# A change to a kernel

A Trainium2 kernel in raw Bass. Each change is traced through the code before it is run; then its result is given, and at the end why.

## The inputs

From the reference program:

~~~python
D_MODEL = 1024
BATCH = 1
SEQ = 512
DEPTH = 2
N_MIXERS = 2
EPS = 1e-6
NEG_INF = -1e30
HG_HEADS = 8
HG_DK = 128
HG_DV = D_MODEL // HG_HEADS
HG_CHUNK = 64
NSA_HEADS = 16
NSA_KV = 4
NSA_GROUP = NSA_HEADS // NSA_KV
NSA_HD = D_MODEL // NSA_HEADS
CMP_LEN = 32
CMP_STRIDE = 16
SEL_LEN = 64
SEL_TOPK = 16
WINDOW = 512
Q_BLOCK = 32
FORCED_SCORE = 1e4
D_FF = 2816
CONV_W = 3
DEPTH_2 = 1
D_MIX = D_MODEL
ATT_WIDTH = D_MIX // 2
POOL_WIDTH = D_MIX - ATT_WIDTH
HEAD_DIM = 64
N_HEADS = ATT_WIDTH // HEAD_DIM
IDX_HEADS = 4
IDX_DIM = 64
IDX_ROPE_DIM = 32
INDEX_TOPK = 256
POOL_WINDOWS = (2, 4, 8, 16)
N_POOL_GROUPS = len(POOL_WINDOWS)
POOL_CH = POOL_WIDTH // N_POOL_GROUPS
ROPE_THETA = 10000.0
NORM_EPS = 1e-6
Q_BLOCK_2 = 128
IN_SPLITS = (ATT_WIDTH, ATT_WIDTH, ATT_WIDTH, IDX_HEADS * IDX_DIM, IDX_DIM, IDX_HEADS, POOL_WIDTH)
IN_COLS = sum(IN_SPLITS)
_drawn_inputs = setup_inputs
def setup_inputs(seed=0):
    out = dict(first_inputs(seed))
    for name, value in second_inputs(seed + 1).items():
        if name != "x":
            out[name + "_2"] = value
    return out
def setup_inputs(seed=0):
    import zlib
    import numpy as np
    out = dict(_drawn_inputs(seed))
    spreads = {}
    factors = {'norm_mix': 4.153,
     'norm_ffn': 4.608,
     'hg_gnorm': 6.855,
     'nsa_cmp_pe': 4.018,
     'ffn_conv_b': 6.146,
     'ffn1_norm_2': 4.722,
     'mix_norm_2': 4.058,
     'q_norm_2': 8.0,
     'k_norm_2': 8.0,
     'ffn2_norm_2': 7.487,
     'pool_scale_2': 2.713}
    for name, (base, spread) in spreads.items():
        noise = np.random.default_rng([zlib.crc32(name.encode()), seed]).standard_normal(out[name].shape)
        drawn = base * np.exp(spread * noise) if base else spread * noise
        out[name] = __import__('jax').numpy.asarray(drawn.astype(out[name].dtype))
    for name, factor in factors.items():
        out[name] = (out[name] * factor).astype(out[name].dtype)
    return out
~~~

## The kernel

This version passes the check below. Parts that the changes do not touch are left out, as marked.

~~~python
import numpy as np
import concourse.bass as bass
import concourse.mybir as mybir
F32 = mybir.dt.float32
F32R = mybir.dt.float32r
I32 = mybir.dt.int32
ALU = mybir.AluOpType
ACT = mybir.ActivationFunctionType
AX = mybir.AxisListType
P = 128
S = 512
D = 1024
KD = D // P
TT = S // P
FF = 2816
KF = FF // P
# ... lines 17 to 20 left out
FIRST = 5
UP_GROUPS = KF // 2
# ... lines 23 to 26 left out
    cols, at = [], {}
    def put(name, a):
        a = np.asarray(a, np.float32).reshape(P, -1)
        at[name] = (sum(c.shape[1] for c in cols), a.shape[1])
# ... lines 31 to 54 left out
class Signal:
    def __init__(self, nc, name, table, found):
        self.sem, self.name, self.n = nc.alloc_semaphore(name), name, 0
        self.table, self.found = table, found
    def up(self, key, by=1):
        self.n += by
        assert (self.name, key) not in self.found, (self.name, key)
        self.found[self.name, key] = self.n
        return self.sem, by
# ... lines 64 to 67 left out
    def at(self, key):
        if not self.table:
            return self.sem, 1
        return self.sem, self.table[self.name, key]
class Lane:
    def __init__(self, e):
        self.e, self.passed = e, {}
    def wait_ge(self, sem, value):
        if self.passed.get(sem.name, 0) < value:
            self.e.wait_ge(sem, value)
            self.passed[sem.name] = value
# ... lines 79 to 84 left out
w_high small_act x_in h_high squared rstd act_evac hg_placed_act hg_turned_kept
head_rstd dsa_exp dsa_kept_act query_high heads_high index_kept relu
w_low mod_unit_added mod_ready small_vec vec_copied x_new scaled h_low dve_evac hg_placed hg_query hg_state head_scaled
nsa_max nsa_rec nsa_kept_vec pe_kept gates_kept c_hidden_bias c_hidden_out c_key_low c_value_kept c_zero_vec c_add c_max c_fac
# ... lines 89 to 95 stand in the diff
silu hid_high
mod_rows mod_rows_kept squares_by_vector final_step hid_scaled pool_mean
first_copied up_part pool_sum feature_made
""".split()
class Kernel:
    def __init__(self, nc, io, const_at, table):
        self.nc, self.io, self.const_at = nc, io, const_at
        self.found = {}
        sem = lambda name: Signal(nc, name, table, self.found)
# ... lines 105 to 111 stand in the diff
        self.phase_landed = sem("phase_landed")
        self.pe, self.act, self.dve, self.pool, self.sp = (Lane(e) for e in (nc.tensor, nc.scalar, nc.vector, nc.gpsimd, nc.sync))
# ... lines 114 to 131 left out
        self.h_hi, self.h_lo = sb("h_hi", [P, KD, S], F32R), sb("h_lo", [P, KD, S], F32R)
# ... lines 133 to 136 left out
        self.m_raw = [sb(f"m_raw{i}", [P, 1024]) for i in range(2)]
        self.m_acc = sb("m_acc", [P, 5, 1024])
        self.mod, self.cvec = sb("mod", [P, 2, 6, KD]), sb("cvec", [P, KD])
# ... lines 140 to 144 left out
        self.mod_rows = sb("mod_rows", [P, 1024], at=self.h_at)
        self.first = [self.m_raw[0][:, :], self.m_raw[1][:, :]] + [self.m_acc[:, k, :] for k in (2, 3, 4)]
# ... lines 147 to 152 left out
        at = ar + 81920 + 5 * 512
# ... lines 154 to 170 left out
        at = [self.m_at]
# ... lines 172 to 215 left out
        self.features_raw = sb("features_raw", [P, KD, S], at=ar + 28672)
# ... lines 217 to 223 left out
        self.gate_raw = sb("gate_raw", [P, 2, S], at=m + 16384)
        self.gate_buf = sb("gate_buf", [P, 2, S], at=m + 8192)
        self.w_hi.append(sb("w_hi2", [P, 1024], F32R, at=m))
        self.w_lo.append(sb("w_lo2", [P, 1024], F32R, at=m + 4096))
        self.scratch = {}
        for tag, base, sq in (("first", ar + 18432, None), ("hg", ar, None), ("ffn_a", ar, ar + 2 * KF * 2048), ("nsa", ar, None)):
# ... lines 230 to 232 left out
        self.sq_sum = {tag: sb(f"sq_sum_{tag}", [P, S], at=ar + ((2 * KF + 2) * 2048 if tag.startswith("ffn") else 7 * 2048))
                       for tag in POOL_SQUARES}
# ... lines 235 to 239 left out
        self.rstd_of = {s: sb(f"rstd_{s}", [P, S], at=ar + 73792 if s == "ffn_c" else m + 14336) for s in ("ffn_b", "ffn_c", "dsa")}
# ... lines 241 to 250 left out
    def vectors(self):
        io, at, used = self.io, {}, [0] * 4
# ... lines 253 to 264 left out
        for layer in range(2):
# ... lines 266 to 269 left out
        io, self.unit = self.io, {}
        self.units, self.loads, self.load_at, self.slot, self.slot_before, self.raw_before = [], [], {}, [], [], []
# ... lines 272 to 274 left out
        def load(key, pieces, slot=None):
# ... lines 276 to 281 left out
        def unit(width, fast=None, slots=SPL):
# ... lines 283 to 350 left out
    def raw(self, u):
# ... lines 352 to 356 left out
    def moving(self, feature, kt):
        if feature.startswith("t"):
            return self.feat[feature][:, kt, 0, :], self.feat[feature][:, kt, 1, :]
        kt, tok = kt + 4 * (feature[1] == "2"), slice(256 * (feature[2] == "2"), 256 * (feature[2] == "2") + 256)
        return self.h_hi[:, kt, tok], self.h_lo[:, kt, tok]
    def cb_of(self, tag, j):
# ... lines 363 to 376 stand in the diff
PRODUCTS = {"p5": ("s1", "t1", "Y"), "p1": ("a11", "b11", "X"), "p7": ("s3", "t3", "Z"), "p6": ("s2", "t2", "W"),
            "p2": ("a12", "b21", "X"), "p4": ("a22", "t4", "Z"), "p3": ("s4", "b22", "Y")}
# ... lines 379 to 396 left out
    first = 4 * ((g + (tag in ("ffn_c", "ffn_d"))) % 2)
    return range(first, first + 4)
OUT_PAIRS = {"hg": (0, 1, 2, 3), "nsa": (0, 1, 2, 3), "dsa": (2, 3, 0, 1)}
DSA_GROUPS = (("index", 1536, 324), ("k", 512, 512), ("q", 0, 512), ("u", 1860, 512), ("v", 1024, 512))
INDEX, KEYS, QUERIES, POOLED, VALUES = range(5)
# ... lines 402 to 405 left out
def norm_order(tag):
    return list(range(KD)) if tag == "first" else [4 * half + n for half in halves_of(tag) for n in range(4)]
# ... lines 408 to 420 left out
def sync_program(K):
    nc, sp = K.nc, K.sp
    def weights(n):
        key, slot, pieces = K.loads[n]
        raw_free(K, sp, key, K.raw_before[n])
        for kk, cols, src in pieces:
            two = K.w_raw[slot][:, :].rearrange("p (kk c) -> p kk c", kk=4 if type(key) is tuple else 2)
# ... lines 428 to 449 left out
def tensor_program(K):
    tensor_start(K)
    tensor_hgrn_in(K)
    tensor_hgrn_mix(K)
# ... lines 454 to 468 stand in the diff
    tensor_stay_busy(K, 7, 7)
    tensor_ffn(K, "ffn_b")
    tensor_ffn(K, "ffn_c")
    tensor_dsa_in(K)
    tensor_dsa_mix(K)
    tensor_ffn(K, "ffn_d")
def tensor_stay_busy(K, count, bank):
    for _ in range(count):
        K.nc.tensor.matmul(K.ps[:, bank, 0:256], K.ones, K.const[:, :], start=True, stop=True)
def tensor_start(K):
# ... lines 479 to 486 left out
    for kt in range(KD):
# ... lines 488 to 496 left out
    tensor_norm_rest(K, "first", 0)
    pe.wait_ge(*K["vec_copied"].at(3))
    for part in range(2):
        pe.wait_ge(*K["mod_ready"].at(("first", 8 * part + 7)))
        tensor_mod_columns(K, (0, part), part, 4 + part)
        tensor_stay_busy(K, 12 if part == 0 else 5, 7)
def tensor_mod_columns(K, part, slot, bank):
    for n in range(KD):
# ... lines 505 to 511 stand in the diff
                                     K.m_acc[:, slot, half * 512:half * 512 + 512], start=True, stop=True)
    ins.then_inc(*K["mod_rows"].up(layer))
def tensor_mod_turn(K, layer, bank):
    K.pe.wait_ge(*K["mod_rows_kept"].at(layer))
    for n in range(KD):
        ins = K.nc.tensor.transpose(K.ps[:, bank + n // 4, n % 4 * P:(n % 4 + 1) * P], K.mod_rows[:, n * P:(n + 1) * P], K.ident)
    ins.then_inc(*K["mod_summed"].up(("turned", layer)))
def tensor_square_sum(K, tag, kt):
    sq, order = K.scratch[tag][0], norm_order(tag)
    src, start = sq[kt % 2], kt == order[0]
    if tag in POOL_SQUARES and kt == order[3]:
        K.pe.wait_ge(*K["squares_added"].at((tag, 3)))
        src, start = K.sq_sum[tag], True
    else:
        K.pe.wait_ge(*K["squared"].at((tag, kt)))
# ... lines 527 to 529 left out
    for kt in norm_order(tag)[first:]:
# ... lines 531 to 536 left out
        ins = K.nc.tensor.matmul(K.ps[:, bank, :], K.ones, total[:, :], start=True, stop=True)
# ... lines 538 to 541 left out
def tensor_unit_products(K, tag, u, items, done=None, midway=None):
    n = 0
    for at, (out, lhsT, rhs, start, stop) in enumerate(items):
        if midway and 2 * at == len(items):
            midway()
        ins = K.nc.tensor.matmul(out, lhsT, rhs, start=start, stop=stop)
# ... lines 548 to 557 left out
def feature_items(K, u, banks, moving=None, count=KD, by_bank=False, first=0):
# ... lines 559 to 561 left out
    order = [(kk, n) for kk in range(2) for n in range(4)]
    for kk, n in sorted(order, key=lambda o: o[1]) if by_bank else order:
        kt, c, out = 2 * u[1] + kk, kk * 512 + n * P, K.ps[:, banks[n], :]
# ... lines 565 to 567 left out
def token_items(K, u, banks, width, by_bank=False, features=None, count=KD):
# ... lines 569 to 571 left out
    order = [(kk, t) for kk in range(2) for t in range(TT)]
    for kk, t in sorted(order, key=lambda o: o[1]) if by_bank else order:
        kt, w = 2 * u[1] + kk, slice(kk * 512, kk * 512 + width)
# ... lines 575 to 578 left out
def hid_items(K, u, n, banks, by_token, by_bank=False):
    items, pair = [], n % UP_GROUPS
    hi, lo, hid_hi, hid_lo = K.hi(u), K.lo(u), K.ring_hi[n % 2], K.ring_lo[n % 2]
    order = [(kk, t) for kk in range(2) for t in range(4)]
# ... lines 583 to 593 left out
def tensor_first_unit(K, h_tag, u0, banks, width=None):
    hi, lo = K.hi(u0), K.lo(u0)
    K.pe.wait_ge(*K["w_low"].at(u0))
    for kt in range(2):
# ... lines 598 to 613 left out
def tensor_group(K, h_tag, u0, banks, width=None, beside=None, tag=None, midway=None, first=False):
# ... lines 615 to 623 left out
        at = (u0 + u, pairs[u])
# ... lines 625 to 736 left out
        for after, fn in ((2, turn), (3, carry), (5, square_sum), (4, output)):
# ... lines 738 to 741 left out
def hgrn_pair(K, p):
    flat = lambda t: t.rearrange("p a t -> p (a t)")
    two = slice(2 * p, 2 * p + 2)
# ... lines 745 to 748 left out
    tile, at = K.decay_at[m] if m else (K.proj[:, 8:16, :].rearrange("p h t -> p (h t)"), 0)
# ... lines 750 to 756 left out
def tensor_out_proj(K, tag):
    pe = K.pe
    pe.wait_ge(*K["mod_ready"].at("mod05"))
# ... lines 760 to 763 left out
def tensor_out_unit(K, tag, i, u):
    gi, pair = HALVES[i], OUT_PAIRS[tag][u]
    at = K.unit[tag + "_out", gi] + u
    K.pe.wait_ge(*K["h_low"].at((tag + "_out", 2 * pair + 1)))
    K.pe.wait_ge(*w_low(K, at))
    def done(n):
        if i and n and tag not in PLAIN:
# ... lines 771 to 776 stand in the diff
    def beside(u):
        if u == 2:
            tensor_plain_sum(K, before)
    def emptied(g):
        if tag in FAST and g >= PLAIN_GROUPS:
# ... lines 782 to 785 left out
        else:
            pe.wait_ge(*K["hid_gated"].at((tag, g, 1)))
            pe.wait_ge(*K["hid_conv"].at((tag, g, 1, 2)))
    for g in range(PLAIN_GROUPS if tag in FAST else UP_GROUPS):
# ... lines 790 to 793 left out
        tensor_group(K, tag, K.unit[tag, g], up_banks(tag, g), beside=beside if before and g == 0 else None,
                     first=g == 0 and not before)
    if tag in FAST:
        tensor_fast_up(K, tag, emptied)
# ... lines 798 to 805 stand in the diff
            pe.wait_ge(*K["w_low"].at(u))
            def done(n, h=h):
                if h and n and tag == "ffn_a":
                    tensor_square_sum(K, tag, norm_order(tag)[n + 2])
            if tag == "ffn_d" and h:
# ... lines 811 to 815 left out
            elif tag == "ffn_d" and h:
                items = token_items(K, (u, pair), banks, 512, by_bank=final, features=(K.hid_hi, K.hid_lo), count=KF)
            else:
                items = feature_items(K, (u, pair), banks, (K.hid_hi, K.hid_lo), KF, by_bank=final)
            tensor_unit_products(K, (tag, half), u, items, done if final else None)
# ... lines 821 to 831 stand in the diff
def tensor_ffn_banks(K, tag, g):
    pe = K.pe
    if tag in PLAIN_BEFORE:
        before = PLAIN_BEFORE[tag]
        pe.wait_ge(*K["x_new"].at((before, norm_order(before)[4 * g + 3])))
        if g:
            pe.wait_ge(*K["rstd"].at((before, "ln")))
            if before == "ffn_b":
                pe.wait_ge(*K["final_step"].at("squares"))
        return
    before = {"ffn_a": "hg", "ffn_b": "nsa"}[tag]
# ... lines 843 to 849 stand in the diff
    if role == "X" and tag not in PLAIN_BEFORE:
        return K["act_evac"].at((tag, "gate", g))
# ... lines 852 to 869 left out
        for kt in range(4):
# ... lines 871 to 880 left out
        kt, c, out = 2 * u[1] + kk, slice(kk * 512, kk * 512 + 48), K.ps[0:48, 4, :]
# ... lines 882 to 1093 left out
            tensor_plain_sum(K, "ffn_c")
# ... lines 1095 to 1207 left out
        ins = K.nc.tensor.transpose(K.ps[:, n, j * P:(j + 1) * P], K.xT[:, half * 4 + j, t * P:(t + 1) * P], K.ident)
# ... lines 1209 to 1235 left out
    elif fast is not None and fast[2] in WEIGHTS_IN:
# ... lines 1237 to 1246 left out
    for tile, first, n, src in K.vec_at.values():
# ... lines 1248 to 1252 left out
    for kt in range(KD):
# ... lines 1254 to 1263 left out
def scalar_squares(K, tag, first, last):
    sq, order = K.scratch[tag][0], norm_order(tag)
    for n in range(first, last):
        kt = order[n]
# ... lines 1268 to 1282 left out
def scalar_norm_apply(K, tag, h_tag, bias, need=None):
# ... lines 1284 to 1286 left out
    for kt in range(KD):
        act.wait_ge(*K["scaled"].at((tag, kt)))
        hi, t = K.h_hi[:, kt, :], nt[kt % 4][:, :]
        K.nc.scalar.activation(hi, t, ACT.Identity, bias=bias(kt)).then_inc(*K["h_high"].up((h_tag, kt)))
# ... lines 1291 to 1294 left out
def scalar_norm(K, tag, h_tag, bias, need=None):
# ... lines 1296 to 1301 left out
    kt = norm_order(tag)[n]
# ... lines 1303 to 1306 left out
def scalar_plain_square(K, tag, n):
    kt = norm_order(tag)[n]
    K.act.wait_ge(*K["x_new"].at((tag, kt)))
    for s in PLAIN_SUMS[tag]:
# ... lines 1311 to 1314 left out
        K.nc.scalar.activation(K.plain_sq[s][n % 2][:, :], K.xT[:, kt, :], ACT.Square,
                               scale=K.v["final_norm"][:, kt:kt + 1] if s == "final" else 1.0).then_inc(*K["squared"].up((s, n)))
# ... lines 1317 to 1321 left out
    ins = nc.scalar.activation(r, K.ps[:, bank, :], ACT.Ln, bias=K.eps, scale=1.0 / D)
    if tag == "ffn_c":
        ins = nc.scalar.activation(K.token_rstd, K.ps[:, bank + 1, 0:TT], ACT.Ln, bias=K.eps, scale=1.0 / D)
    ins.then_inc(*K["rstd"].up((tag, "ln")))
    act.wait_ge(*K["rstd"].at((tag, "ln")))
    ins = nc.scalar.activation(r, r, ACT.Exp, scale=-0.5)
    if tag == "ffn_c":
        ins = nc.scalar.activation(K.token_rstd, K.token_rstd, ACT.Exp, scale=-0.5)
# ... lines 1330 to 1333 left out
        nc.scalar.activation(r, r, ACT.Ln, bias=K.eps, scale=1.0 / D).then_inc(*K["rstd"].up(("final", "ln")))
        act.wait_ge(*K["rstd"].at(("final", "ln")))
        nc.scalar.activation(r, r, ACT.Exp, scale=-0.5).then_inc(*K["rstd"].up("final"))
# ... lines 1337 to 1377 left out
        nc.scalar.activation(hgrn_tiles(K, h)[2], K.ps[:, 2 + h % 2, :], ACT.Square).then_inc(*K["squared"].up(("head", h)))
# ... lines 1379 to 1384 left out
        nc.scalar.activation(r, r, ACT.Exp, scale=-0.5).then_inc(*K["head_rstd"].up(h))
# ... lines 1386 to 1395 left out
        for after, fn in ((2, keep_turned), (5, rstd), (4, square), (6, high)):
# ... lines 1397 to 1430 left out
    K.nc.scalar.add_instruction(mybir.InstLoadActFuncSet(name=K.nc.get_next_instruction_name(), act_func_set_id=LN_EXP, ins=[], outs=[]))
def scalar_mod_rows(K, layer, bank):
# ... lines 1433 to 1442 stand in the diff
        for kt in range(4 * (u - 2), 4 * (u - 2) + 4):
            K.act.wait_ge(*K["x_new"].at((before, kt)))
            K.nc.scalar.activation(K.features_raw[:, kt, :], K.xT[:, kt, :], ACT.Copy, scale=K.plain_gain[before][:, kt:kt + 1]) \
                .then_inc(*K["h_high"].up((tag, "raw", kt)))
    if u >= 4:
        name = ("t1", "t3", "t2", "t4")[u - 4]
        K.act.wait_ge(*K["feature_made"].at((tag, name)))
        K.nc.scalar.activation(K.feat[name][:, :, 0, :], K.feat_raw[name][:, :, 1, :], ACT.Copy).then_inc(*K["h_high"].up((tag, name)))
def scalar_fast_up(K, tag, conv):
    nc, act, order, first = K.nc, K.act, fast_order(), K.unit[tag, PLAIN_GROUPS, "p5"]
    early = slice(0, 256)
    def first_sum(g):
        return K.ps[:, fast_bank(tag, g, "X"), :].rearrange("p (f t) -> p f t", f=2)
    def gate(g):
        act.wait_ge(*(K["up_part"].at((tag, g, "gate2")) if conv is None else K["hid_conv"].at((tag, g, 1, 2))))
        nc.scalar.activation(K.gate_buf[:, :, :], K.gate_buf[:, :, :], ACT.Silu).then_inc(*K["silu"].up((tag, g)))
    def begin_conv(g):
        wt, bias = K.v[f"conv_w{conv}"].rearrange("p (w k) -> p w k", w=3), K.v[f"conv_b{conv}"]
        act.wait_ge(*K["act_evac"].at((tag, "gate", g)))
        act.wait_ge(*K["up_part"].at((tag, g, "gate1")))
        act.wait_ge(*K["hid_gated"].at((tag, g - 1) if g > PLAIN_GROUPS else (tag, g - 1, 1)))
        for j in range(2):
            f = 2 * g + j
            nc.scalar.activation(K.gate_buf[:, j, :], K.gate_raw[:, j, :], ACT.Identity, bias=bias[:, f:f + 1], scale=wt[:, 2, f:f + 1])                 .then_inc(*K["act_evac"].up((tag, "conv", g, j)))
    for n, (g, product) in enumerate(order):
        if 0 < n < len(order) + SPL - 3:
            scalar_split(K, first + n + 3)
        if product == "p1":
            act.wait_ge(*K["unit_multiplied"].at(first + n))
            if g > PLAIN_GROUPS:
                act.wait_ge(*K["up_part"].at((tag, g - 1, "gate1")))
            nc.scalar.activation(K.u2[:, :, :], first_sum(g), ACT.Copy).then_inc(*K["first_copied"].up((tag, g)))
            if conv is not None and g > PLAIN_GROUPS:
                gate(g - 1)
        elif product == "p2" and conv is not None:
            act.wait_ge(*K["unit_multiplied"].at(first + n))
            if g > PLAIN_GROUPS:
                act.wait_ge(*K["hid_conv"].at((tag, g - 1, 1, 2)))
            nc.scalar.activation(K.gate_raw[:, :, early], first_sum(g), ACT.Copy).then_inc(*K["act_evac"].up((tag, "gate", g)))
        elif product == "p3":
            if conv is None:
                gate(g)
            else:
                begin_conv(g)
        if g == UP_GROUPS - 1 and product in ("p7", "p6"):
            scalar_hid_high(K, tag, int(product == "p6"))
    if conv is not None:
        gate(UP_GROUPS - 1)
def scalar_hid_high(K, tag, n):
    pair, act = n % UP_GROUPS, K.act
    if n < 2:
        act.wait_ge(*K["unit_multiplied"].at(K.unit[tag, UP_GROUPS - 1, ("p5", "p7")[n]]))
    else:
        act.wait_ge(*K["unit_multiplied"].at(K.unit[tag, "down"] + n - 2))
    act.wait_ge(*K["hid_gated"].at((tag, pair, 1) if pair < PLAIN_GROUPS else (tag, pair)))
    K.nc.scalar.activation(K.ring_hi[n % 2][:, :, :], K.hid[:, 2 * pair:2 * pair + 2, :], ACT.Copy).then_inc(*K["hid_high"].up((tag, n)))
def scalar_ffn(K, tag, conv=False):
    nc, act = K.nc, K.act
    for g in range(PLAIN_GROUPS if tag in FAST else UP_GROUPS):
        u0 = K.unit[tag, g]
        for u in range(4):
# ... lines 1504 to 1511 stand in the diff
                scalar_features(K, tag, 4 * g + u)
        act.wait_ge(*K["unit_multiplied"].at(u0 + 3))
        if tag in FAST and g == PLAIN_GROUPS - 1:
            scalar_split(K, u0 + 7)
        for j in range(2):
            act.wait_ge(*(K["hid_conv"].at((tag, g, j, 2)) if conv else K["hid_scaled"].at((tag, g, j))))
            nc.scalar.activation(K.cb_of(tag, j), K.cb_of(tag, j), ACT.Silu).then_inc(*K["silu"].up((tag, g, j)))
        for j in range(0 if tag in FAST else 2):
# ... lines 1520 to 1533 stand in the diff
            if tag in PLAIN:
                scalar_plain_high(K, tag, n - UP_GROUPS)
                scalar_plain_square(K, tag, n - UP_GROUPS)
            else:
                scalar_squares(K, tag, n - UP_GROUPS, n - UP_GROUPS + 1)
# ... lines 1539 to 1554 left out
def scalar_nsa_in(K):
# ... lines 1556 to 1584 left out
    nc.scalar.activation(K.c_sig[:, :, 0:31], K.ps[:, 7, 0:124].rearrange("p (a b) -> p a b", a=4), ACT.Sigmoid,
                         bias=K.c_bias[:, 0:1]).then_inc(*K["c_gate"].up(0))
# ... lines 1587 to 1589 left out
        at, w = ROW_AT[t], (t + 1) * P
        sc, j = K.n_p[u % 3][:, at:at + w], u % 3
        act.wait_ge(*K["nsa_max"].at((u, t)))
        nc.scalar.activation(sc, sc, ACT.Exp, bias=K.n_mx[:, j, t:t + 1], scale=-1.0, accum_out=K.n_rs[:, j, t:t + 1]) \
            .then_inc(*K["nsa_exp"].up((u, t)))
    def keep_turned(u, bank):
        at, w = {4: (0, 512), 6: (1024, 256)}[bank]
# ... lines 1597 to 1648 left out
def scalar_dsa_in(K):
# ... lines 1650 to 1673 left out
        nc.scalar.activation(ss, ss, ACT.Ln, bias=K.eps, scale=1.0 / 64).then_inc(*K["head_rstd"].up(("dsa", name, "ln")))
        act.wait_ge(*K["head_rstd"].at(("dsa", name, "ln")))
        nc.scalar.activation(ss, ss, ACT.Exp, scale=-0.5).then_inc(*K["head_rstd"].up(("dsa", name)))
# ... lines 1677 to 1680 left out
    def evac(gi, n):
# ... lines 1682 to 1690 left out
        nc.scalar.activation(dst[:, n, :], K.ps[:, 4 * (gi % 2) + n, 0:width], ACT.Copy,
                             scale=1.0 if gi == POOLED else K.token_rstd[:, n:n + 1]).then_inc(*K["act_evac"].up(("dsa", gi, n)))
# ... lines 1693 to 1725 left out
        at, w = ROW_AT[t], (t + 1) * P
        sc, j = K.d_p[u % 3][:, at:at + w], u % 3
        act.wait_ge(*K["dsa_max"].at((u, t)))
        nc.scalar.activation(sc, sc, ACT.Exp, bias=K.d_mx[:, j, t:t + 1], scale=-1.0, accum_out=K.d_rs[:, j, t:t + 1]) \
            .then_inc(*K["dsa_exp"].up((u, t)))
    def keep_turned(u, bank):
        at, w = {4: (0, 512), 6: (1024, 256)}[bank]
# ... lines 1733 to 1742 left out
        nc.scalar.activation(d, d, ACT.Copy, scale=1.0 / (2 << n)).then_inc(*K["pool_mean"].up(n))
# ... lines 1744 to 1765 left out
def vector_program(K):
    vector_start(K)
    vector_hgrn_in(K)
# ... lines 1769 to 1778 stand in the diff
    vector_out_proj(K, "nsa", lambda kt: K.mod[:, 1, 2, kt:kt + 1])
    vector_norm_apply(K, "nsa", "ffn_b", lambda kt: K.mod[:, 1, 4, kt:kt + 1], lambda kt: K.mod[:, 1, 3, kt:kt + 1], "ms14")
    K.nc.vector.tensor_tensor(K.plain_gain["ffn_b"], K.v["final_norm"], K.v["ffn1_norm_2"], ALU.mult).then_inc(*K["small_vec"].up("gain"))
    vector_ffn(K, "ffn_b", lambda kt: K.mod[:, 1, 5, kt:kt + 1], conv=1)
    vector_ffn(K, "ffn_c", lambda kt: 0.5)
# ... lines 1784 to 1787 left out
def vector_split(K, u):
# ... lines 1789 to 1793 left out
    hi = K.half(K.hi(u), width).bitcast(F32)
    K.nc.vector.tensor_tensor(K.half(K.lo(u), width), K.half(K.raw(u), width), hi, ALU.subtract) \
# ... lines 1796 to 1803 stand in the diff
        dve.wait_ge(*K["mod_unit_added"].at((layer, part, kt - 1)))
        ins = K.nc.vector.scalar_tensor_tensor(acc, raw, c, acc, ALU.mult, ALU.add)
    ins.then_inc(*K["mod_unit_added"].up((layer, part, kt)))
def vector_mod_add(K, layer, part, bank):
    K.dve.wait_ge(*K["mod_summed"].at((layer, part)))
    K.nc.vector.tensor_tensor(K.mod[:, layer, part, :], K.ps[:, bank, 0:KD], K.mod_b[:, layer, part, :], ALU.add) \
        .then_inc(*K["mod_ready"].up(f"mod{layer}{part}"))
def vector_mod_add_turned(K, layer, first, bank):
    K.dve.wait_ge(*K["mod_summed"].at(("turned", layer)))
    turned = K.ps[:, bank:bank + 2, :].rearrange("p b (n c) -> p (b n) c", c=P)
    for j in range(4):
        K.nc.vector.tensor_tensor(K.mod[:, layer, first + j, :], turned[:, :, 32 * j], K.mod_b[:, layer, first + j, :], ALU.add) \
            .then_inc(*K["mod_ready"].up(f"mod{layer}{first + j}"))
def vector_scales(K, layer, part, gain):
    dst = K.mod[:, layer, part, :]
    K.dve.wait_ge(*K["mod_ready"].at(f"mod{layer}{part}"))
    K.nc.vector.scalar_tensor_tensor(dst, dst, 1.0, K.v[gain][:, layer * KD:(layer + 1) * KD], ALU.add, ALU.mult) \
        .then_inc(*K["mod_ready"].up(f"ms{layer}{part}"))
def vector_start(K):
# ... lines 1823 to 1838 left out
    for u in range(2 * KD):
        part, kt, slot = u // KD, u % KD, u % FIRST
        acc, c = K.m_acc[:, part, :], K.cvec[:, kt:kt + 1]
# ... lines 1842 to 1893 left out
def vector_plain_tail(K, tag, gain, unit):
    order = norm_order(tag)
# ... lines 1896 to 1951 left out
def vector_hgrn_mix(K):
# ... lines 1953 to 1991 left out
    def states(h):
# ... lines 1993 to 1997 left out
        for c in range(TT - 1):
            add = K.ps[:, 6, c * P:(c + 1) * P]
# ... lines 2000 to 2069 left out
def vector_features(K, tag, u):
    nc, dve, raw = K.nc, K.dve, K.features_raw
# ... lines 2072 to 2096 left out
def vector_fast_up(K, tag, conv):
    nc, dve, first, before = K.nc, K.dve, K.unit[tag, PLAIN_GROUPS, "p5"], PLAIN_BEFORE.get(tag)
    gate_buf, gate_raw, u2 = K.gate_buf, K.gate_raw, K.u2[:, :, :]
    early, late = slice(0, 256), slice(256, 512)
    part = lambda g, name: K["up_part"].at((tag, g, name))
    made = lambda g, name: K["up_part"].up((tag, g, name))
    two = lambda g: K.hid[:, 2 * g:2 * g + 2, :]
# ... lines 2104 to 2106 left out
    def end_conv(g):
        wt = K.v[f"conv_w{conv}"].rearrange("p (w k) -> p w k", w=3)
# ... lines 2109 to 2118 left out
    order = fast_order()
# ... lines 2120 to 2159 left out
def vector_hid_low(K, tag, n):
    pair, ring = n % UP_GROUPS, n % 2
# ... lines 2162 to 2164 left out
def vector_ffn(K, tag, gain, conv=None):
    nc, dve, cb = K.nc, K.dve, [K.cb_of(tag, j) for j in range(2)]
    before = PLAIN_BEFORE.get(tag)
    if conv is not None:
        wt, bias = K.v[f"conv_w{conv}"].rearrange("p (w k) -> p w k", w=3), K.v[f"conv_b{conv}"]
    for g in range(PLAIN_GROUPS if tag in FAST else UP_GROUPS):
# ... lines 2171 to 2210 left out
        for j in range(2):
# ... lines 2212 to 2214 left out
            nc.vector.tensor_tensor(K.hid[:, 2 * g + j, :] if tag in FAST else cb[j], cb[j], ups[j], ALU.mult).then_inc(*K["hid_gated"].up((tag, g, j)))
        for j in range(0 if tag in FAST else 2):
            hi = K.hid_hi[:, 2 * g + j, :]
            dve.wait_ge(*K["hid_high"].at((tag, g, j)))
            nc.vector.tensor_tensor(K.hid_lo[:, 2 * g + j, :], cb[j], hi.bitcast(F32), ALU.subtract) \
                .then_inc(*K["hid_low"].up((tag, g, j)))
    if tag in FAST:
        vector_fast_up(K, tag, conv)
    down, order = K.unit[tag, "down"], norm_order(tag)
    if tag == "ffn_c":
        dve.wait_ge(*K["x_new"].at(("final", KD - 1)))
    for n in range(KF - 1):
# ... lines 2227 to 2235 stand in the diff
        if tag in PLAIN and 0 <= n - UP_GROUPS < 4:
            vector_plain_low(K, tag, n - UP_GROUPS)
        if tag == "ffn_d" and 2 <= n - UP_GROUPS < 6:
            vector_store(K, n - UP_GROUPS - 2, order[0] // 4)
# ... lines 2240 to 2389 left out
def vector_dsa_in(K):
    nc, dve = K.nc, K.dve
    rounds = iter([(t, n) for t in (3, 2, 1) for n in range(P // 8)])
    def part(t):
# ... lines 2394 to 2519 left out
def vector_add_by_token(K, t, half, gain):
    x = K.out_tok[:, t, half * 512:(half + 1) * 512]
    K.dve.wait_ge(*(K["unit_multiplied"].at(K.unit["ffn_d", "down"] + KF - 1) if t == TT - 1 else K["feature_sum"].at((("ffn_d", half), t))))
    K.nc.vector.scalar_tensor_tensor(x, K.ps[:, 4 + t, :], gain, x, ALU.mult, ALU.add).then_inc(*K["out_copied"].up((t, half)))
# ... lines 2524 to 2527 left out
def gpsimd_program(K):
    K.pool.wait_ge(*K["mod_ready"].at("mod01"))
    for m in range(5):
        o, w = K.const_at[f"level{m}"]
        K.nc.gpsimd.dma_start(K.c2[f"level{m}"], K.io["const2"][:, o:o + w]).then_inc(*K.levels_landed.more("hg"))
    for m in range(34):
        gpsimd_mod_load(K, m)
        if 13 <= m < 20:
            gpsimd_decay(K, m - 12)
    gpsimd_hgrn_mix(K)
# ... lines 2538 to 2556 stand in the diff
    gpsimd_plain_squares(K, "ffn_c")
    gpsimd_phase(K, "dsa", "ffn_c")
    gpsimd_dsa(K)
    gpsimd_plain_squares(K, "dsa")
    gpsimd_sums(K, "ffn_d")
def gpsimd_features_raw(K, tag):
    K.pool.wait_ge(*K["h_low"].at((tag, KD - 1)))
    for j in range(4):
        two = slice(2 * j, 2 * j + 2)
        K.pool.wait_ge(*K["w_low"].at(K.unit[tag, 0] + min(j + 3, 5)))
        K.nc.gpsimd.tensor_tensor(K.features_raw[:, two, :], K.h_hi[:, two, :].bitcast(F32), K.h_lo[:, two, :].bitcast(F32), ALU.add)             .then_inc(*K["pool_sum"].up((tag, "raw", j)))
def gpsimd_sums(K, tag):
    def add(g, name, block, after, value):
        slot = fast_slot(g, after)
        K.pool.wait_ge(*value)
        out = K.w_raw[slot][:, :].rearrange("p (kk c) -> p kk c", kk=4)
        K.nc.gpsimd.dma_start(out, K.blocks[tag, g, block], accum_op=ALU.add).then_inc(*K.sum_landed[sum_signal(g, after)].up((tag, g, name), 16))
    def landed(g, name):
        return K.raw_landed[fast_slot(g, name)].at((tag, g, name))
    def first(g):
        add(g, "s1", "a22", "chain", landed(g, "chain"))
    def third(g):
        add(g, "s3", "a21", "third", landed(g, "third"))
    def summed(g, product, after):
        chain, block = K.w_raw[fast_slot(g, "chain")][:, :], ADDED[product]
        K.pool.wait_ge(*K.raw_landed[fast_slot(g, block)].at((tag, g, block)))
        K.pool.wait_ge(*K["w_low"].at(K.unit[tag, g, after]))
        K.nc.gpsimd.tensor_tensor(chain, chain, K.w_raw[fast_slot(g, block)][:, :], ALU.add).then_inc(*K["pool_sum"].up((tag, g, PRODUCTS[product][0])))
    first(PLAIN_GROUPS)
    third(PLAIN_GROUPS)
    for g in range(PLAIN_GROUPS, UP_GROUPS):
        summed(g, "p6", "p5")
        if g + 1 < UP_GROUPS:
            first(g + 1)
        summed(g, "p3", "p6")
        if g + 1 < UP_GROUPS:
            third(g + 1)
def gpsimd_squares(K, tag):
    sq, acc, order = K.scratch[tag][0], K.sq_sum[tag], norm_order(tag)
    for n in range(1, 4):
        K.pool.wait_ge(*K["squared"].at((tag, order[n])))
        if n > 1:
            K.pool.wait_ge(*K["squares_added"].at((tag, n - 1)))
        K.nc.gpsimd.tensor_tensor(acc[:, :], sq[0][:, :] if n == 1 else acc[:, :], sq[n % 2][:, :], ALU.add) \
            .then_inc(*K["squares_added"].up((tag, n)))
def gpsimd_plain_squares(K, tag):
    for n in range(1, 4):
        for s in PLAIN_SUMS[tag]:
            sq, total = K.plain_sq[s], K.plain_sum[s][:, :]
            K.pool.wait_ge(*K["squared"].at((s, n)))
            if n > 1:
                K.pool.wait_ge(*K["squares_added"].at((s, n - 1)))
            K.nc.gpsimd.tensor_tensor(total, sq[0][:, :] if n == 1 else total, sq[n % 2][:, :], ALU.add) \
                .then_inc(*K["squares_added"].up((s, n)))
# ... lines 2611 to 2634 stand in the diff
    K.nc.gpsimd.tensor_tensor(decay(K, m, 0, KD).unsqueeze(2), ends(d, 0), ends(d, 1), ALU.mult).then_inc(*K["hg_total"].up(m))
def gpsimd_hgrn_mix(K):
    nc, pool = K.nc, K.pool
# ... lines 2638 to 2665 left out
    for i in range(KD + 6):
# ... lines 2667 to 2669 left out
            key(5, 4 + i)
        if 0 <= i - 6:
            gate(i - 6)
def gpsimd_phase(K, tag, after):
    nc = K.nc
    K.pool.wait_ge(*(K["hid_gated"].at((after, UP_GROUPS - 1)) if after in FAST else K["hid_low"].at((after, UP_GROUPS - 1, 1)) if after in PLAIN else
                     K["x_squares_summed"].at((after, norm_order(after)[-1]))))
    for n in {"nsa": ["dist", "dist_c", "slope", "seen"], "dsa": ["cos", "sin", "cos_i", "sin_i", "tri", "corr"]}[tag]:
        o, w = K.const_at[n]
        nc.gpsimd.dma_start(K.c2[n], K.io["const2"][:, o:o + w]).then_inc(*K.phase_landed.more(tag))
    if tag == "nsa":
        for kv in range(2):
            nc.gpsimd.dma_start(K.w1[:, kv, :, :], K.io["nsa_cmp_w1"][0, kv].rearrange("(m p) h -> p m h", p=P)) \
                .then_inc(*K.phase_landed.more(tag))
            nc.gpsimd.dma_start(K.w2[64 * kv:64 * kv + 64, :], K.io["nsa_cmp_w2"][0, kv]).then_inc(*K.phase_landed.more(tag))
        nc.gpsimd.dma_start(K.pe_rows, K.io["nsa_cmp_pe"][0].rearrange("a l d -> (a l) d")).then_inc(*K.phase_landed.more(tag))
    else:
        nc.gpsimd.dma_start(K.pool_w[:, :, :], K.io["pool_w_2"][0].rearrange("g c d -> c g d")).then_inc(*K.phase_landed.more(tag))
        for n, name in enumerate(("q_norm_2", "k_norm_2")):
            nc.gpsimd.dma_start(K.qk_gain[:, n, :], K.io[name][0].partition_broadcast(P)).then_inc(*K.phase_landed.more(tag))
def gpsimd_nsa(K):
# ... lines 2691 to 2693 left out
    def bias(head):
# ... lines 2695 to 2712 left out
    def scale(u):
# ... lines 2714 to 2753 left out
def gpsimd_dsa(K):
# ... lines 2755 to 2778 left out
    def scale(u):
# ... lines 2780 to 2823 left out
_OUT = (1, S, D)
def kernel(**inputs):
# ... lines 2826 to 2831 left out
    def build(counts):
        nc = bacc.Bacc("TRN2", target_bir_lowering=False, num_devices=1)
        io = {}
        for n, a in arrays.items():
            io[n] = nc.dram_tensor("in_" + n, a.shape, mybir.dt.from_np(a.dtype), kind="ExternalInput").ap()
        io["out"] = nc.dram_tensor("out", _OUT, F32, kind="ExternalOutput").ap()
# ... lines 2838 to 2842 left out
~~~

## The check

Each version is built for the chip and then run in the instruction-level simulator with its race detector on. The run must end, and the outputs must be finite and agree with the reference within bounds. A version can fail by a data race, a semaphore race, a deadlock, NaN or inf, wrong values, a read of memory that it has not written, or a refusal by the build. The simulator fills memory that was never written with NaN and refuses most reads of bytes that still belong to an earlier tile. The race detector takes semaphore waits and drains, with what follows from them, as order. Queue order serves between TensorE's matmuls and transposes, except in the row-tile case below; on another engine it does not order a compute instruction's write after an earlier compute instruction's read, whatever the distance. It also counts as data races, when nothing orders them, two engines on one PSUM bank and 32-partition quadrant, reads included; two matmuls from different row tiles of one tiling mode into one bank and quadrant; and two Pool instructions in which different Q7 cores both read or both write the same 16 partitions, the cores being counted from each operand's start partition. A wait on an engine's compute instruction covers its earlier compute instructions. Most reads of SBUF or PSUM bytes last written under another tensor's name are refused, padding included.

## Change 1, to the kernel above

~~~diff
--- before.py
+++ after.py
@@ -89,7 +89,7 @@
 dsa_max dsa_rec dsa_kept_vec head_summed
 heads_low index_acc topk_max topk_out masked rotated_v tables_v pool_corrected pooled out_copied x_by_token x_by_token_kept
 hid_conv hid_gated hid_low
-mod_unit_by_pool mod_unit_times_c squares_added
+squares_added
 nsa_bias nsa_scaled key_twice c_zero c_bias c_less c_scaled
 w_low_pool dsa_scaled
 hg_key hg_total gated_g rotated_q rotated_k pool_step
@@ -105,7 +105,7 @@
         self.sig = {n: sem(n) for n in SIGNALS}
         self.raw_landed = [sem(f"raw_landed{i}") for i in range(RAW + MORE_RAW)]
         self.sum_landed = [sem(f"sum_landed{i}") for i in range(4)]
-        self.mod_landed = [sem(f"mod_landed{i}") for i in range(2)]
+        self.mod_landed = [sem(f"mod_landed{i}") for i in range(3)]
         self.first_landed = [sem(f"first_landed{i}") for i in range(FIRST)]
         self.first_rows_landed, self.rows_landed, self.x_landed = sem("first_rows_landed"), sem("rows_landed"), sem("x_landed")
         self.levels_landed, self.out_stored = sem("levels_landed"), sem("out_stored")
@@ -363,14 +363,25 @@
         return self.gate_buf[:, j, :] if tag in FAST else self.cb[j][:, :]
     def half(self, t, width):
         return t[:, :].rearrange("p (a b) -> p a b", a=2)[:, :, 0:width]
-MOD_BY_VECTOR = 40
-MOD_BESIDE = [(0, 2, 0), (0, 3, 1), (0, 4, 2), (0, 5, 3), (1, 5, 0), (1, 0, 0), (1, 1, 1), (1, 2, 2), (1, 3, 3), (1, 4, 4)]
+MODS_HG, MODS_A = 40, 72
+def mod_signal(m):
+    return m % 3 if MODS_HG <= m < MODS_A else m % 2
+def mod_buffer(K, m):
+    if m >= MODS_A:
+        return K.m_acc[:, 2 + m % 2, :]
+    return (K.m_raw[0][:, :], K.m_raw[1][:, :], K.m_acc[:, 4, :])[mod_signal(m)]
+def mods_beside(tag, n):
+    if tag == "ffn_a":
+        first = MODS_HG + n + (n + 1) // 2
+        return range(first, min(first + 1 + (n + 1) % 2, MODS_A))
+    return range(MODS_A + n, MODS_A + n + 1) if tag == "ffn_b" and n < KD else ()
+MOD_BESIDE = [(0, 2, 0), (0, 3, 1), (0, 4, 2), (0, 5, 3), (1, 0, 0), (1, 1, 0), (1, 2, 1), (1, 3, 2), (1, 4, 3), (1, 5, 4)]
 POOL_SQUARES = ("hg", "ffn_a", "nsa")
 HALVES = (1, 0)
 PLAIN = {"ffn_b": "ffn_c", "ffn_c": "dsa_in", "dsa": "ffn_d"}
 PLAIN_BEFORE = {h_tag: tag for tag, h_tag in PLAIN.items()}
 PLAIN_SUMS = {"ffn_b": ("ffn_b", "final"), "ffn_c": ("ffn_c",), "dsa": ("dsa",)}
-FAST = ("ffn_b", "ffn_c", "ffn_d")
+FAST = ("ffn_a", "ffn_b", "ffn_c", "ffn_d")
 PLAIN_GROUPS = 2
 MORE_RAW = 6
 FAST_SPL = 3
@@ -454,15 +465,16 @@
     tensor_out_proj(K, "hg")
     tensor_norm_rest(K, "hg", 6)
     K.pe.wait_ge(*K["x_new"].at(("hg", 7)))
-    K.pe.wait_ge(*K["mod_unit_added"].at((1, 5, KD - 1)))
-    tensor_mod_columns(K, (1, 5), 0, 5)
+    K.pe.wait_ge(*K["mod_unit_added"].at((1, 0, KD - 1)))
+    tensor_mod_columns(K, (1, 0), 0, 5)
     tensor_stay_busy(K, 4, 7)
     tensor_ffn(K, "ffn_a")
     tensor_norm_rest(K, "ffn_a", 6)
-    K.pe.wait_ge(*K["mod_unit_by_pool"].at((1, 4, KD - 1)))
     K.pe.wait_ge(*K["x_new"].at(("ffn_a", 7)))
-    tensor_mod_columns(K, (1, 4), 4, 6)
-    tensor_stay_busy(K, 4, 3)
+    for part in (2, 3, 4):
+        K.pe.wait_ge(*K["mod_unit_added"].at((1, part, KD - 1)))
+        tensor_mod_columns(K, (1, part), part - 1, part + 3)
+    tensor_stay_busy(K, 1, 3)
     tensor_nsa_in(K)
     tensor_nsa_mix(K)
     tensor_norm_rest(K, "nsa", 6)
@@ -505,7 +517,7 @@
         ins = K.nc.tensor.matmul(K.ps[:, bank, n:n + 1], K.m_acc[:, slot, n * P:(n + 1) * P], K.ones[:, 0:1], start=True, stop=True)
     ins.then_inc(*K["mod_summed"].up(part))
 def tensor_mod_rows(K, layer, bank):
-    K.pe.wait_ge(*(K["mod_unit_by_pool"].at((1, 3, KD - 1)) if layer else K["mod_unit_added"].at((0, 5, KD - 1))))
+    K.pe.wait_ge(*K["mod_unit_added"].at((0, 5, KD - 1)))
     for half in range(2):
         for slot in range(4):
             ins = K.nc.tensor.matmul(K.ps[32 * slot:32 * slot + 32, bank + half, :], K.ones[:, 0:32],
@@ -771,6 +783,7 @@
             tensor_square_sum(K, tag, norm_order(tag)[n + 2])
     items = feature_items(K, (at, pair), range(4 * gi, 4 * gi + 4), by_bank=u == 3, first=2 * OUT_PAIRS[tag][0])
     tensor_unit_products(K, (tag, gi), at, items, done if u == 3 else None)
+MOD_AMID = {"ffn_a": (1, 0), "ffn_b": (5, 4)}
 def tensor_ffn(K, tag):
     pe = K.pe
     before = PLAIN_BEFORE.get(tag)
@@ -798,8 +811,8 @@
     for h, half in enumerate(halves_of(tag)):
         banks = range(4 * half, 4 * half + 4)
         emptied(UP_GROUPS - 2 + h)
-        if tag == "ffn_a" and h:
-            pe.wait_ge(*K["mod_ready"].at("mod13"))
+        if tag in MOD_AMID and h:
+            pe.wait_ge(*K["mod_ready"].at("mod1%d" % MOD_AMID[tag][0]))
         for pair in range(UP_GROUPS):
             u, final = K.unit[tag, "down"] + h * UP_GROUPS + pair, pair == UP_GROUPS - 1
             pe.wait_ge(*K["hid_low"].at((tag, h * UP_GROUPS + pair) if tag in FAST else (tag, pair, 1)))
@@ -821,11 +834,11 @@
             if tag == "ffn_d" and h == 0 and pair == 4:
                 emptied(UP_GROUPS - 1)
                 tensor_x_by_token(K, halves_of(tag)[1])
-            if tag == "ffn_a" and h == 0 and pair == 4:
+            if tag in MOD_AMID and h == 0 and pair == 8:
+                part, slot = MOD_AMID[tag]
                 emptied(UP_GROUPS - 1)
-                tensor_mod_rows(K, 1, 0)
-            elif tag == "ffn_a" and h == 0 and pair == 7:
-                tensor_mod_turn(K, 1, 2)
+                pe.wait_ge(*K["mod_unit_added"].at((1, part, KD - 1)))
+                tensor_mod_columns(K, (1, part), slot, 0)
             if h and 1 <= pair < 5:
                 if tag == "ffn_d":
                     tensor_store(K, pair - 1, halves_of(tag)[0])
@@ -843,7 +856,7 @@
     if g == 0:
         pe.wait_ge(*K["rstd"].at((before, "ln")))
     elif tag == "ffn_a":
-        pe.wait_ge(*K["mod_ready"].at("mod15"))
+        pe.wait_ge(*K["mod_ready"].at("mod10"))
     pe.wait_ge(*K["x_new"].at((before, 3)))
 FREED_BY = {"X": "gate0", "Y": "gate1", "Z": "up0", "W": "u2"}
 def fast_freed(K, tag, g, role):
@@ -1433,10 +1446,6 @@
     K.act.wait_ge(*K["mod_rows"].at(layer))
     K.nc.scalar.activation(K.mod_rows[:, :], K.ps[:, bank:bank + 2, :].rearrange("p b c -> p (b c)"), ACT.Copy) \
         .then_inc(*K["mod_rows_kept"].up(layer))
-def scalar_mod_unit(K, m):
-    raw, kt = K.m_raw[m % 2][:, :], m % KD
-    K.act.wait_ge(*K.mod_landed[m % 2].at(m))
-    K.nc.scalar.activation(raw, raw, ACT.Copy, scale=K.cvec[:, kt:kt + 1]).then_inc(*K["mod_unit_times_c"].up(m))
 def scalar_features(K, tag, u):
     before = PLAIN_BEFORE.get(tag)
     if before and 2 <= u < 4:
@@ -1504,8 +1513,6 @@
             scalar_split(K, u0 + u + 2)
             if tag in FAST and (g, u) == (PLAIN_GROUPS - 1, 3):
                 scalar_split(K, u0 + 6)
-            if tag == "ffn_a" and g < 10:
-                scalar_mod_unit(K, MOD_BY_VECTOR + 4 * g + u)
             if g == 0 and u == 2 and tag in PLAIN_BEFORE:
                 scalar_plain_rstd(K, PLAIN_BEFORE[tag])
             if tag in FAST:
@@ -1520,14 +1527,12 @@
             act.wait_ge(*K["hid_gated"].at((tag, g, j)))
             nc.scalar.activation(K.hid_hi[:, 2 * g + j, :], K.cb[j][:, :], ACT.Copy).then_inc(*K["hid_high"].up((tag, g, j)))
     if tag in FAST:
-        scalar_fast_up(K, tag, 1 if conv else None)
+        scalar_fast_up(K, tag, {"ffn_a": 0, "ffn_b": 1}.get(tag))
     down = K.unit[tag, "down"]
     for n in range(KF - 1):
         scalar_split(K, down + n + 2)
         if tag in FAST and n + 2 < KF:
             scalar_hid_high(K, tag, n + 2)
-        if tag == "ffn_a" and n == 5:
-            scalar_mod_rows(K, 1, 0)
         if tag == "ffn_d" and 5 <= n < 9:
             scalar_x_by_token(K, n - 5, halves_of(tag)[1])
         if tag != "ffn_d" and 0 <= n - UP_GROUPS < 4:
@@ -1769,10 +1774,11 @@
     vector_hgrn_mix(K)
     vector_out_proj(K, "hg", lambda kt: K.mod[:, 0, 2, kt:kt + 1], 4)
     vector_norm_apply(K, "hg", "ffn_a", lambda kt: K.mod[:, 0, 4, kt:kt + 1], lambda kt: K.mod[:, 0, 3, kt:kt + 1], "ms04")
-    vector_mod_add(K, 1, 5, 5)
+    vector_mod_add(K, 1, 0, 5)
     vector_ffn(K, "ffn_a", lambda kt: K.mod[:, 0, 5, kt:kt + 1], conv=0)
     vector_norm_apply(K, "ffn_a", "nsa_in", lambda kt: K.mod[:, 1, 1, kt:kt + 1], lambda kt: K.mod[:, 1, 0, kt:kt + 1], "ms11")
-    vector_mod_add(K, 1, 4, 6)
+    for part in (2, 3, 4):
+        vector_mod_add(K, 1, part, part + 3)
     vector_scales(K, 1, 4, "norm_ffn")
     vector_nsa_in(K)
     vector_nsa_mix(K)
@@ -1796,8 +1802,8 @@
         .then_inc(*K["w_low"].up(u))
 def vector_mod_unit(K, m):
     dve, (layer, part, slot), kt = K.dve, MOD_BESIDE[m // KD], m % KD
-    raw, acc, c = K.m_raw[m % 2][:, :], K.m_acc[:, slot, :], K.cvec[:, kt:kt + 1]
-    dve.wait_ge(*K.mod_landed[m % 2].at(m))
+    raw, acc, c = mod_buffer(K, m), K.m_acc[:, slot, :], K.cvec[:, kt:kt + 1]
+    dve.wait_ge(*K.mod_landed[mod_signal(m)].at(m))
     if kt == 0:
         ins = K.nc.vector.tensor_scalar(acc, raw, c, None, ALU.mult)
     else:
@@ -2227,9 +2233,12 @@
         vector_split(K, down + n + 2)
         if tag in FAST and n + 2 < KF:
             vector_hid_low(K, tag, n + 2)
-        if tag == "ffn_a" and n == 8:
-            vector_mod_add_turned(K, 1, 0, 2)
-            vector_scales(K, 1, 1, "norm_mix")
+        for m in mods_beside(tag, n):
+            vector_mod_unit(K, m)
+        if tag in MOD_AMID and n == 9:
+            vector_mod_add(K, 1, MOD_AMID[tag][0], 0)
+            if tag == "ffn_a":
+                vector_scales(K, 1, 1, "norm_mix")
         if n == UP_GROUPS:
             for kt in order[:4]:
                 vector_add_to_x(K, tag, kt, gain)
@@ -2538,19 +2547,21 @@
     for m in range(34, 39):
         gpsimd_mod_load(K, m)
     gpsimd_squares(K, "hg")
-    for m in range(39, 42):
+    gpsimd_mod_load(K, 39)
+    gpsimd_features_raw(K, "ffn_a")
+    gpsimd_sums(K, "ffn_a")
+    for m in range(MODS_HG, MODS_HG + 25):
         gpsimd_mod_load(K, m)
-    for m in range(MOD_BY_VECTOR, 80):
-        gpsimd_mod_unit(K, m)
-        if m + 2 < 80:
-            gpsimd_mod_load(K, m + 2)
     gpsimd_squares(K, "ffn_a")
+    for m in range(MODS_HG + 25, MODS_A):
+        gpsimd_mod_load(K, m)
     gpsimd_phase(K, "nsa", "ffn_a")
     gpsimd_nsa(K)
     gpsimd_squares(K, "nsa")
-    if "ffn_b" in FAST:
-        gpsimd_features_raw(K, "ffn_b")
-        gpsimd_sums(K, "ffn_b")
+    gpsimd_features_raw(K, "ffn_b")
+    gpsimd_sums(K, "ffn_b")
+    for m in range(MODS_A, 80):
+        gpsimd_mod_load(K, m)
     gpsimd_plain_squares(K, "ffn_b")
     if "ffn_c" in FAST:
         gpsimd_sums(K, "ffn_c")
@@ -2611,24 +2622,16 @@
 def gpsimd_mod_load(K, m):
     layer, part, slot = MOD_BESIDE[m // KD]
     kt = m % KD
-    if m >= 2:
-        before = MOD_BESIDE[(m - 2) // KD]
-        K.pool.wait_ge(*K["mod_unit_added" if m - 2 < MOD_BY_VECTOR else "mod_unit_by_pool"].at((before[0], before[1], (m - 2) % KD)))
-    K.nc.gpsimd.dma_start(K.m_raw[m % 2][:, :], K.io["ada_w"][layer, kt * P:(kt + 1) * P, part * D:(part + 1) * D]) \
-        .then_inc(*K.mod_landed[m % 2].up(m, 16))
-def gpsimd_mod_unit(K, m):
-    pool, (layer, part, slot), kt = K.pool, MOD_BESIDE[m // KD], m % KD
-    raw, acc = K.m_raw[m % 2][:, :], K.m_acc[:, slot, :]
-    pool.wait_ge(*K["mod_unit_times_c"].at(m))
-    if kt == 0:
-        pool.wait_ge(*K["mod_rows"].at(0))
-        if slot == 0:
-            pool.wait_ge(*K["mod_summed"].at((1, 5)))
-        ins = K.nc.gpsimd.tensor_copy(acc, raw)
-    else:
-        pool.wait_ge(*K["mod_unit_by_pool"].at((layer, part, kt - 1)))
-        ins = K.nc.gpsimd.tensor_tensor(acc, acc, raw, ALU.add)
-    ins.then_inc(*K["mod_unit_by_pool"].up((layer, part, kt)))
+    started, ahead = (0, 2) if m < MODS_HG else (MODS_HG, 3) if m < MODS_A else (MODS_A, 2)
+    if m - ahead >= started:
+        before = MOD_BESIDE[(m - ahead) // KD]
+        K.pool.wait_ge(*K["mod_unit_added"].at((before[0], before[1], (m - ahead) % KD)))
+    elif started:
+        tag = "ffn_a" if m < MODS_A else "ffn_b"
+        K.pool.wait_ge(*K["unit_multiplied"].at(K.unit[tag, "down"] - 1))
+        K.pool.wait_ge(*K["hid_gated"].at((tag, UP_GROUPS - 1)))
+    K.nc.gpsimd.dma_start(mod_buffer(K, m), K.io["ada_w"][layer, kt * P:(kt + 1) * P, part * D:(part + 1) * D]) \
+        .then_inc(*K.mod_landed[mod_signal(m)].up(m, 16))
 def gpsimd_decay(K, m):
     K.pool.wait_ge(*(K["hg_total"].at(m - 1) if m > 1 else K["small_vec"].at(("f", KD - 1))))
     d = decay(K, m - 1, 0, KD)
~~~

### Trace

1. Hunks in order.
 - Signals: `mod_unit_by_pool` and `mod_unit_times_c` leave the list; `squares_added` stays.
 - `mod_landed` grows from 2 to 3 semaphores.
 - New `mod_signal`, `mod_buffer`, `mods_beside`; `MOD_BESIDE` is reordered; `FAST` gains `ffn_a`.
 - Tensor: columns for (1,0) in bank 5 before `ffn_a`; (1,2), (1,3), (1,4) from slots 1, 2, 3 into banks 5, 6, 7 after it; `MOD_AMID` columns into bank 0 at pair 8 of `ffn_a` and `ffn_b`.
 - Scalar: `scalar_mod_unit` and its call go, as does the row copy at n = 5; the conv index becomes a dict lookup.
 - Vector: mod units run inside the down loop; `vector_mod_add` at n = 9.
 - GpSimd: loads 40..64, then `gpsimd_squares(K, "ffn_a")`, then loads 65..71; loads 72..79 in `ffn_b`; `gpsimd_mod_unit` goes; load waits are rewritten.

2. Does `mods_beside` cover each unit once? KF = 22, so n runs 0..20. For `ffn_a`, first = 40 + n + (n+1)//2. n = 0 gives 40, 41; n = 1 gives 42; n = 2 gives 43, 44; n = 13 gives 60; n = 14 gives 61, 62; n = 20 gives 70, 71. All 32 units appear once, in order. For `ffn_b`, n = 0..7 gives 72..79. Complete.

3. Parts and slots. m//8 = 4 is (1,0,0), 5 is (1,1,0), 6 is (1,2,1), 7 is (1,3,2), 8 is (1,4,3), 9 is (1,5,4). `tensor_mod_columns(K, (1, part), part - 1, part + 3)` reads slots 1, 2, 3, which match. `MOD_AMID` gives (1, 0) and (5, 4), which match too. Units 40..71 use slot 4 only as a raw buffer; 72..79 use slots 2 and 3 as raw and 4 as accumulator. No unit's raw buffer is its accumulator.

4. Do two loads in flight share a semaphore? 40 goes to signal 1, 41 to 2, 42 to 0; load 43 (signal 1) waits for 40 to be added. From 72 on the parity alternates with two ahead. The Trainium skill asks for one semaphore per in-flight slot, and that holds here.

5. Can unit 40's write of slot 0 meet an earlier reader? Vector has passed `vector_mod_add(K, 1, 0, 5)`, which waits for the (1,0) columns. Load 40 waits for `unit_multiplied` of down - 1 and `hid_gated` of (`ffn_a`, 10), and Vector waits for load 40. That also orders the write after the gating reads. Closed by `K.pool.wait_ge(*K["hid_gated"].at((tag, UP_GROUPS - 1)))`.

6. Is the new `mod15` visible to the `ffn_b` additions at n = 11? Vector's own order is no fence, as the skill says for the same engine's read after write. But `vector_split` and `vector_hid_low` at n = 11 come first; `hid_high` 13 on Scalar waits for `unit_multiplied(down + 11)`, and Tensor waits for `mod15` before that unit. The wait of `vector_hid_low` on `hid_high` stands in left-out lines, but it subtracts the high part, so it needs that value. The order holds.

7. Do the waits at pair 8 turn in a circle? Unit 47 is added at n = 4 and unit 79 at n = 7. Tensor's pair 8 needs the low parts made at Vector's n = 6. Vector at n = 9 waits for `mod_summed`, raised right after pair 8. No cycle there.

8. Now Pool's single stream: loads 40..64 all stand before the squares. Could that hold up Scalar? `if m - ahead >= started` with ahead = 3 makes load 64 wait for unit 61. By step 2, unit 61 is added by Vector at n = 14, after that trip's `vector_split(K, down + n + 2)` and `vector_hid_low(K, tag, n + 2)`, that is `hid_low` 16. The latter needs `hid_high` 16, which Scalar makes at its own n = 14, by `scalar_hid_high(K, tag, n + 2)`.

9. What must Scalar pass before its n = 14? At n = 11, 12, 13 it runs `scalar_squares(K, tag, n - UP_GROUPS, n - UP_GROUPS + 1)`, indices 0, 1, 2. The squares use two buffers: Pool reads `sq[0]` and `sq[n % 2]`, Tensor `sq[kt % 2]`. Index 0 fills `sq[0]`, index 1 fills `sq[1]`, and index 2 fills `sq[0]` again. The first reader of index 0's value is Pool's n = 1 addition: `sq[0][:, :] if n == 1 else acc`, which raises `squares_added` (`ffn_a`, 1). Tensor skips the early squares and takes `K.sq_sum[tag]` at order[3], so nobody else frees `sq[0]`.

10. Is Scalar's wait before index 2 visible? The body of `scalar_squares` past `kt = order[n]` is left out. Its need is nevertheless fixed by the printed reader: without an order after Pool's n = 1 addition, overwriting `sq[0]` would be a write racing a read by another engine, and the same function serves the `hg` squares in the version that passes. So index 2 waits for `squares_added` 1, directly or through something following it.

11. Closing the circle:
 - Scalar at n = 13 waits for `squares_added` 1 from Pool.
 - Pool reaches `gpsimd_squares(K, "ffn_a")` only after issuing load 64.
 - Load 64 waits for unit 61 on Vector.
 - Vector's unit 61 at n = 14 stands behind `hid_low` 16, which waits for `hid_high` 16.
 - Scalar issues `hid_high` 16 at n = 14, behind its n = 13 square.
 Each link is program order on one queue or a semaphore wait, so no schedule escapes it. Could unit 61 come at n = 13? There (n+1)%2 = 0, so the range is one long: 60 only. Load 63 waits for 60 and passes; load 64 does not. The stall is short by exactly one load.

12. Remaining places. `gpsimd_phase(K, "nsa", "ffn_a")` now takes the `hid_gated` branch because `ffn_a` is in FAST, where it formerly waited for the last `x_squares_summed`. The phase's DMAs could then start around Vector's n = 18, while `hid` pair 10 or the squares are live. The addresses of the nsa tables are left out, so an overlap stays open; it would come later in the run than step 11. Whether left-out lines still name `MOD_BY_VECTOR` is also unseen.

13. Weighing. The units, slots, landing semaphores and bank 0 columns hold together. The circle Scalar, Pool, Vector, Scalar in step 11 is met on every schedule, once the `ffn_a` down products reach the second half; the possible overlap of step 12 lies behind it. An unseen link is Scalar's wait on `squares_added`, which two square buffers require. The forecast is that the run stops there with engines waiting on each other.

Verdict before the run: it deadlocks (chance of passing: 10 in 100).

### Result

The version deadlocked.

~~~text
DeadlockException: Deadlock detected!
simulate(): machine quiescent with 8 timeline(s) still parked — deadlock:
  Core 0: ACT waits for PL, PL waits for DVE, DVE waits for ACT.
  Core 0: ACT is stuck at I-16478 (Activation, kernel.py:1289): squares_added (Sem198) is 3 and must be >= 4. PL I-23171 (TensorTensor, kernel.py:2611) would add 1, but comes 1 instruction after I-23169, where PL is stuck; 17 more instructions would add to it.
  Core 0: PL is stuck at I-23169 (DMACopy, kernel.py:2633): mod_unit_added (Sem154) is 61 and must be >= 62. DVE I-19918 (TensorScalarPtr, kernel.py:1811) would add 1, but comes 3 instructions after I-19913, where DVE is stuck; 18 more instructions would add to it.
  Core 0: DVE is stuck at I-19913 (TensorTensor, kernel.py:1801): w_high (Sem137) is 127 and must be >= 128. ACT I-16481 (Activation, kernel.py:1255) would add 1, but comes 2 instructions after I-16478, where ACT is stuck; 344 more instructions would add to it.
  Core 0: PE is stuck at I-5306 (EventSemaphore, just before kernel.py:559): hid_low (Sem197) is 16 and must be >= 17. DVE I-19915 (TensorTensor, kernel.py:2169) would add 1, but comes 1 instruction after I-19913, where DVE is stuck; 71 more instructions would add to it.
  Core 0: SP is stuck at I-569 (DMACopy, kernel.py:439): w_low (Sem153) is 127 and must be >= 128. DVE I-19913 (TensorTensor, kernel.py:1801) would add 1, but DVE is stuck at it; 338 more instructions would add to it.
~~~

## Trying a fix

Step 11 found it: ACT needs `squares_added` 4 (`hg` gave 3), PL's load 64 needs `mod_unit_added` 62, DVE needs `w_high` 128. Load 64 must follow the squares. Step 12's weakened `gpsimd_phase` wait is also restored, its overlap being only likely.

~~~diff
--- before.py
+++ after.py
@@ -2551,8 +2551,8 @@
     gpsimd_features_raw(K, "ffn_a")
     gpsimd_sums(K, "ffn_a")
-    for m in range(MODS_HG, MODS_HG + 25):
+    for m in range(MODS_HG, MODS_HG + 24):
         gpsimd_mod_load(K, m)
     gpsimd_squares(K, "ffn_a")
-    for m in range(MODS_HG + 25, MODS_A):
+    for m in range(MODS_HG + 24, MODS_A):
         gpsimd_mod_load(K, m)
     gpsimd_phase(K, "nsa", "ffn_a")
@@ -2676,5 +2676,5 @@
 def gpsimd_phase(K, tag, after):
     nc = K.nc
-    K.pool.wait_ge(*(K["hid_gated"].at((after, UP_GROUPS - 1)) if after in FAST else K["hid_low"].at((after, UP_GROUPS - 1, 1)) if after in PLAIN else
+    K.pool.wait_ge(*(K["hid_gated"].at((after, UP_GROUPS - 1)) if after in FAST and after in PLAIN else K["hid_low"].at((after, UP_GROUPS - 1, 1)) if after in PLAIN else
                      K["x_squares_summed"].at((after, norm_order(after)[-1]))))
     for n in {"nsa": ["dist", "dist_c", "slope", "seen"], "dsa": ["cos", "sin", "cos_i", "sin_i", "tri", "corr"]}[tag]:
~~~

Load 63 waits only for unit 60, added at n = 13 behind `hid_high` 15, which Scalar makes before its square of index 2. Pool then reaches the squares, and loads 64 and 65 are needed only at n = 16. The restored phase wait is the one that `ffn_a` had before; loads 40 to 71 and the squares, all that the `ffn_a` down loop still needs of Pool, stand ahead of it, so it adds no circle. Left-out addresses and the waits of `tensor_nsa_in` on banks 5 to 7 remain the risk. Chance of passing: 77 in 100.

The patched version passed the check.

The run confirms that 24 loads ahead of the squares break the circle; the patched version was not run on a chip. The fault is cured, with all 32 units kept. "Load 64 must follow the squares" is too strong: it must follow the n = 1 addition. Given up are its issue before the additions and the early start of the `nsa` phase. That second hunk guesses at left-out addresses, and no run tested it alone.

## Why change 1 failed

The deciding rule comes from the code and the message: each engine takes its waits in program order, so a load's wait also holds the work queued behind it.

In the earlier passing kernel the `gpsimd_squares(K, "ffn_a")` call also followed every load. Loads 42 to 79 there waited on Pool's own copies and additions, fed by Scalar multiplications in the gating trips, before the down loop.

A chip would hang too, as the Trainium skill's page "Debugging Trainium Hangs" lists unsatisfiable semaphore waits as a cause.

The trace in hindsight. The forecast before the run was right. Steps 8 to 11 decided it, and they hold. Step 11 closes the circle through `hid_high` 16; the message shows Vector stopping earlier in the same trip, at the split that step 8 also names.

Step 10 rested on left-out lines of `scalar_squares`; the message's wait on `squares_added` bears it out. The patched version was built and ran to the end, so the doubt about a leftover `MOD_BY_VECTOR` is settled for the code that the build reaches.

Step 12's overlap was never run to a result. In the patched version `ffn_a` waits for the last `x_squares_summed` again, so whether the early start was a fault stays open.

To carry over. When loads paced by another engine's additions are queued ahead of work that any other engine needs, work out for the last load in that run which trip frees it, and check that this trip does not depend on the work queued behind.
